# A change to a kernel

A Trainium2 kernel in raw Bass. Each change is traced through the code before it is run; then its result is given, and at the end why.

## The inputs

From the reference program:

~~~python
D_MODEL = 1024
BATCH = 1
SEQ = 256
DEPTH = 2
N_EVEN = (DEPTH + 1) // 2
N_ODD = DEPTH // 2
MIX_WIDTH = D_MODEL
HEAD_DIM = 64
GMLP_GROUPS = 4
GMLP_CHUNK = 128
GMLP_DIM = MIX_WIDTH // 2 // GMLP_GROUPS
GMLP_WIDTH = GMLP_GROUPS * GMLP_DIM
MOBA_HEADS = (MIX_WIDTH // 2) // HEAD_DIM
MOBA_WIDTH = MOBA_HEADS * HEAD_DIM
MOBA_BLOCK = 256
MOBA_TOPK = 3
MOBA_Q_BLOCK = 64
ROPE_THETA = 500000.0
ROPE_DIM = HEAD_DIM // 4
SB_HEADS = MIX_WIDTH // HEAD_DIM
SB_Q_BLOCK = 128
PEER_HEADS = 8
PEER_NKEYS = 128
PEER_NEXPERTS = PEER_NKEYS * PEER_NKEYS
PEER_DKEY = 256
PEER_TOPK = 16
PEER_TOKEN_CHUNK = 128
EVEN_IN = 2 * GMLP_WIDTH + 3 * MOBA_WIDTH
ODD_IN = 3 * SB_HEADS * HEAD_DIM
EPS = 1e-6
kernel_name = "hybrid_gmlp_moba_stickbreak_peer"
_drawn_inputs = setup_inputs
def setup_inputs(seed: int = 0) -> dict:
    key = jax.random.key(seed)
    ks = jax.random.split(key, 20)
    nrm = jax.random.normal
    f32 = jnp.float32
    D = D_MODEL
    return {
        "x": nrm(ks[0], (BATCH, SEQ, D), f32),
        "c": nrm(ks[1], (BATCH, D), f32),
        "w_mod": nrm(ks[2], (DEPTH, D, 6 * D), f32) * (0.5 * D ** -0.5),
        "b_mod": nrm(ks[3], (DEPTH, 6 * D), f32) * 0.02,
        "norm_mix": 1.0 + 0.02 * nrm(ks[4], (DEPTH, D), f32),
        "norm_ffn": 1.0 + 0.02 * nrm(ks[5], (DEPTH, D), f32),
        "even_w_in": nrm(ks[6], (N_EVEN, D, EVEN_IN), f32) * D ** -0.5,
        "gmlp_v_gain": 1.0 + 0.02 * nrm(ks[7], (N_EVEN, GMLP_GROUPS, GMLP_DIM), f32),
        "gmlp_w_s": nrm(ks[8], (N_EVEN, GMLP_GROUPS, GMLP_CHUNK, GMLP_CHUNK), f32) * GMLP_CHUNK ** -0.5,
        "gmlp_b_s": 1.0 + 0.02 * nrm(ks[9], (N_EVEN, GMLP_GROUPS, GMLP_CHUNK), f32),
        "moba_q_gain": 1.0 + 0.02 * nrm(ks[10], (N_EVEN, HEAD_DIM), f32),
        "moba_k_gain": 1.0 + 0.02 * nrm(ks[11], (N_EVEN, HEAD_DIM), f32),
        "even_w_out": nrm(ks[12], (N_EVEN, MIX_WIDTH, D), f32) * MIX_WIDTH ** -0.5,
        "odd_w_in": nrm(ks[13], (N_ODD, D, ODD_IN), f32) * D ** -0.5,
        "odd_w_out": nrm(ks[14], (N_ODD, MIX_WIDTH, D), f32) * MIX_WIDTH ** -0.5,
        "peer_w_q": nrm(ks[15], (DEPTH, D, PEER_HEADS * PEER_DKEY), f32) * D ** -0.5,
        "peer_subkeys": nrm(ks[16], (DEPTH, PEER_HEADS, 2, PEER_NKEYS, PEER_DKEY // 2), f32) * (PEER_DKEY // 2) ** -0.5,
        "peer_u": nrm(ks[17], (DEPTH, PEER_NEXPERTS, D), f32) * D ** -0.5,
        "peer_v": nrm(ks[18], (DEPTH, PEER_NEXPERTS, D), f32),
    }
def setup_inputs(seed=0):
    import zlib
    import numpy as np
    out = dict(_drawn_inputs(seed))
    spreads = {}
    factors = {'gmlp_v_gain': 4.157, 'gmlp_b_s': 3.329, 'moba_q_gain': 5.358, 'moba_k_gain': 5.675}
    for name, (base, spread) in spreads.items():
        noise = np.random.default_rng([zlib.crc32(name.encode()), seed]).standard_normal(out[name].shape)
        drawn = base * np.exp(spread * noise) if base else spread * noise
        out[name] = __import__('jax').numpy.asarray(drawn.astype(out[name].dtype))
    for name, factor in factors.items():
        out[name] = (out[name] * factor).astype(out[name].dtype)
    return out
~~~

## The kernel

This version passes the check below. Parts that the changes do not touch are left out, as marked.

~~~python
from contextlib import ExitStack
import numpy as np
import concourse.bass as bass
from concourse import mybir
D, T, P = 1024, 256, 128
C = D // P
TT = T // P
HEADS, TOPK, NKEYS = 8, 16, 128
SLOTS = HEADS * TOPK
MODC = 6 * C
HALF = NKEYS // 2
GROUP, STEP = 4, 8
STEPS = T // STEP
EVEN_T, ODD_T, OUT_T, WQ_T = 20, 24, 8, 16
GM = 4
LAYERS = 2
ROPE_HALF, HEAD = 8, 64
EPS = 1e-6
NEG = -1e30
RAW = 4
MOD_FIRST, MOD_MIX, MOD_WQ, MOD_D, MOD_ALL = 8, 12, 4, 12, LAYERS * MODC // 2
BEFORE_D = MOD_FIRST + MOD_MIX + MOD_WQ
BEFORE_MIX1 = BEFORE_D + MOD_D
AHEAD = 5
def projection_order(l):
    order = []
    if l == 0:
        order += [(half, g) for g in range(GM // 2) for half in ("ga", "gb")] + [("u", g) for g in range(GM)]
    for d in range(2 if l == 0 else 4):
        order += [("va", d), ("vb", d), ("q", 2 * d), ("k", 2 * d), ("q", 2 * d + 1), ("k", 2 * d + 1)]
    return order
class Count:
    def __init__(self):
        self.n = 0
    def add(self, k=1):
        self.n += k
        return self.n
class Body:
    def __init__(self, eng, sem):
        self.eng, self.sem, self.n = eng, sem, 0
    def seq(self, ins):
        self.n += 1
        ins.then_inc(self.sem, 1)
        self.wait()
    def go(self, ins):
        self.n += 1
        ins.then_inc(self.sem, 1)
    def wait(self, back=0):
        self.eng.wait_ge(self.sem, self.n - back)
    def end(self):
        self.eng.sem_clear(self.sem)
        self.n = 0
class Tile:
    def __init__(self, first, dyn=0):
        self.st, self.dyn = first, dyn
        self.slot, self.pair = first % RAW, first % 2
    def count(self, k=0):
        return self.st + k + self.dyn
    def loaded(self):
        return 16 * (self.st // RAW + 1) + (16 // RAW) * self.dyn
    def has(self, k):
        return self.st >= k or not isinstance(self.dyn, int)
def program(nc, A, O):
    f32, f32r, u32, bf16 = mybir.dt.float32, mybir.dt.float32r, mybir.dt.uint32, mybir.dt.bfloat16
    ALU, ACT, AX = mybir.AluOpType, mybir.ActivationFunctionType, mybir.AxisListType
    ctx = ExitStack()
    with ctx:
        def sb(name, shape, dt=f32):
            return ctx.enter_context(nc.sbuf_tensor(name, shape, dt))
        def sem(name):
            return ctx.enter_context(nc.semaphore(name))
# ... lines 72 to 84 left out
        kept_c = nc.dram_tensor("kept_c", (1, D), f32, kind="Internal").ap()
# ... lines 86 to 92 left out
        small = sb("small", [P, 64])
# ... lines 94 to 113 left out
        yT = low(C, T)
# ... lines 115 to 120 left out
        qk_raw, qk, vbuf = high(2, 2, T), high(2, 2, T), high(2, 2, TT, P)
        sqqk, rstd, qn, rot = high(2, T), high(2, T), high(2, T), high(2, T)
        st_, pr, aT = high(2, 384), high(2, 384), high(2, 384)
        blk64, rotM, ropeC, ropeS = high(P), high(P), high(T), high(T)
# ... lines 125 to 128 left out
        AFTER_NORM = NKEYS * T // 2 + 2 * C * T + 2 * T
# ... lines 130 to 144 left out
        bank = [ctx.enter_context(nc.psum_tensor(f"bank{b}", [P, 512], f32)) for b in range(8)]
        def stream_bank(t):
            return bank[4 + t.slot][:, 0:T]
        def norm_bank(k):
            return bank[0 if k == 2 else 2]
# ... lines 150 to 155 left out
        act_evac = sem("act_evac")
# ... lines 157 to 164 left out
        qsq, qss, qsd, qn_ready, qrot, qk_ready = (sem(n) for n in (
            "qsq", "qss", "qsd", "qn_ready", "qrot", "qk_ready"))
        z_ready, s_sub, s_exp, p_ready, pT_ready, a_ready, yp_ready, y_ready = (sem(n) for n in (
            "z_ready", "s_sub", "s_exp", "p_ready", "pT_ready", "a_ready", "yp_ready", "y_ready"))
        z_ln, sp_ready, cum_ready = sem("z_ln"), sem("sp_ready"), sem("cum_ready")
        cur_ready, cur_used, picks_ready, keys_done = (sem(n) for n in (
# ... lines 171 to 173 left out
        y_copied, yT_ready, out_done = sem("y_copied"), sem("yT_ready"), sem("out_done")
        base, acts = [], []
        n = a = 0
        for l in range(LAYERS):
            b, ae = {}, {}
            for name, tiles, by in (("proj", EVEN_T if l == 0 else ODD_T, "a"), ("out", OUT_T, "d"),
                                    ("wq", WQ_T, "a"), ("u", NKEYS, "a"), ("v", NKEYS, "")):
                b[name], ae[name] = n, a
                n += tiles
                a += tiles if by == "a" else 0
            base.append(b)
            acts.append(ae)
        SRC = [{"proj": A["even_in"], "out": A["even_out"]}, {"proj": A["odd_in"], "out": A["odd_out"]}]
        MHI = 2 * C + 1
        block = ctx.enter_context(nc.Block())
        @block.sync
        def _(sp):
            def load(t, src):
                if t.has(RAW):
                    sp.wait_ge(lo_done, t.count(1 - RAW))
                sp.dma_start(raw[:, t.slot, :], src).then_inc(raw_in[t.slot], 16)
            def load_all(src, first, count, body=RAW):
                with sp.Fori(0, count // body) as i:
                    for s in range(body):
                        load(Tile(first + s, i * body), src[i * body + s])
            sp.dma_start(cact, A["c"].broadcast_to([P, D])).then_inc(c_in, 16)
            def load_mod(q):
                if q >= 4:
                    sp.wait_ge(mod_used, 2 * (q - 3))
                sp.dma_start(modw[:, q % 4, :, :], A["w_mod"][q]).then_inc(mod_first_in[q % 4], 16)
# ... lines 204 to 237 left out
        def _(pool):
            def load_mod(q, dyn=0):
                pool.wait_ge(mod_used, 2 * (q - 3 + dyn))
                pool.dma_start(modw[:, q % 4, :, :], A["w_mod"][q + dyn]).then_inc(mod_in[q % 4], 16)
# ... lines 242 to 266 left out
            pool.wait_ge(c_ready, 1)
            pool.tensor_copy(small[:, 48:49], ones[:, 0:1]).then_inc(keys_done, 1)
            pool.dma_start(kept_c, cact[0:1, :]).then_inc(c_kept, 16)
            with pool.Fori(0, (MOD_MIX + MOD_WQ) // 4) as i:
# ... lines 271 to 274 left out
            pool.wait_ge(c_kept, 16)
            pool.dma_start(cact, kept_c.broadcast_to([P, D])).then_inc(c_back, 16)
            with pool.Fori(0, (MOD_ALL - BEFORE_D) // 4) as i:
                for s in range(4):
# ... lines 279 to 281 left out
        def _(act):
            own = Count()
            def hi(t):
                act.wait_ge(raw_in[t.slot], t.loaded())
                if t.has(2):
                    act.wait_ge(tile_done, t.count(-1))
                act.activation(whi[:, t.pair, :], raw[:, t.slot, :], ACT.Copy).then_inc(hi_done, 1)
            def evac(t, out, func=ACT.Copy, scale=1.0, h=None):
                act.wait_ge(tile_done, t.count(1))
                src = stream_bank(t)
                if h is not None:
                    src = bank[4 + t.slot][:, :].rearrange("p (a b) -> p a b", a=TT)[:, :, P * h:P * (h + 1)]
                act.activation(out, src, func, scale=scale).then_inc(act_evac, 1)
            def square(k, c):
                if k:
                    act.wait_ge(x_ready, 8 * (k - 1) + c + 1)
                act.activation(sq[:, c, :], xT[:, c, :], ACT.Square).then_inc(sq_ready, 1)
            def power(out, src, scale, done):
                act.activation(out, src, ACT.Ln, bias=eps[:, 0:1], scale=scale).then_inc(act_own, 1)
                act.wait_ge(act_own, own.add())
                act.activation(out, out, ACT.Exp, scale=-0.5).then_inc(done, 1)
            def norm(l, w):
                k, sh = 2 * l + w, 3 * C * w
                act.preload_act_table_set("natural_log_exp_and_others")
                for s in range(2):
                    hi(Tile(base[l]["wq" if w else "proj"] + s))
                act.wait_ge(ss_ready, k + 1)
                power(rs, norm_bank(k)[:, 0:T], 1.0 / D, rs_ready)
                for c in range(C):
                    act.wait_ge(h_ready, 8 * k + c + 1)
                    act.activation(mhi[:, c, :], hf[:, c, :], ACT.Identity,
                                   bias=modv[:, l, sh + c:sh + c + 1]).then_inc(mhi_ready, 1)
            act.preload_act_table_set("natural_log_exp_and_others")
            act.wait_ge(c_in, 16)
            act.activation(junk, cact, ACT.Exp, scale=-1.0).then_inc(act_own, 1)
            act.wait_ge(act_own, own.add())
            act.activation(junk, junk, ACT.Ln, bias=1.0).then_inc(act_own, 1)
            act.wait_ge(act_own, own.add())
            act.activation(junk, junk, ACT.Exp, scale=-1.0).then_inc(exp_c, 1)
            act.wait_ge(const_in, 16 * 6)
# ... lines 322 to 324 left out
            for l in range(LAYERS):
# ... lines 326 to 333 left out
                for kind, k in projection_order(l):
# ... lines 335 to 342 left out
                    else:
                        to, r = (qk_raw if l == 0 else qk), "qk".index(kind)
                        outs.append([(to[:, k % 2, r, :], ACT.Copy, 0.125 if l and kind == "q" else 1.0, None)])
                def step(s):
                    if 2 <= s < len(outs):
                        hi(Tile(pj + s))
                    if 2 <= s < len(outs) + 2:
                        kind, k = projection_order(l)[s - 2]
                        done = k - 1 if kind in ("q", "k") else 2 * k - 2 if kind == "vb" else 0
                        if done > 0:
                            act.wait_ge(y_ready, 4 * l + done)
                        for out, func, scale, h in outs[s - 2]:
                            evac(Tile(pj + s - 2), out, func, scale, h)
                for s in range(first + AHEAD):
                    step(s)
                    if l == 0 and s == 6:
                        act.wait_ge(gvar, 1)
                        power(small[:, 16:24], small[:, 8:16], 1.0 / P, gsd)
                act.preload_act_table_set("natural_log_exp_and_others")
                for p in range(pairs):
                    s, e = first + 3 * p + AHEAD, 4 * l + p + 1
                    step(s)
                    if l == 0:
                        act.wait_ge(act_evac, acts[0]["proj"] + s - 1 - p % 2)
                        act.activation(sqqk, qk_raw[:, p % 2, :, :], ACT.Square).then_inc(qsq, 1)
                        step(s + 1)
                        act.wait_ge(qss, p + 1)
                        power(rstd.rearrange("p a b -> p (a b)"), bank[3][:, :], 1.0 / HEAD, qsd)
                        step(s + 2)
                        act.wait_ge(s_sub, e)
                        act.activation(pr, st_, ACT.Exp, scale=0.125).then_inc(s_exp, 1)
                        for h in range(2):
                            act.wait_ge(pT_ready, 2 * p + h + 1)
                            act.activation(aT[:, h, :], bank[h][:, 0:384], ACT.Copy).then_inc(a_ready, 1)
                    else:
                        step(s + 1)
                        act.wait_ge(z_ready, e)
                        for h in range(2):
                            ins = act.activation(pr[:, h, :], bank[h][:, 0:384], ACT.Abs)
                        ins.then_inc(act_own, 1)
                        act.wait_ge(act_own, own.add())
                        act.activation(pr, pr, ACT.Exp, scale=-1.0).then_inc(act_own, 1)
                        act.wait_ge(act_own, own.add())
                        act.activation(pr, pr, ACT.Ln, bias=1.0).then_inc(z_ln, 1)
                        step(s + 2)
                        for h in range(2):
                            act.wait_ge(cum_ready, 2 * p + h + 1)
                            act.activation(aT[:, h, :], bank[h][:, 0:384], ACT.Exp).then_inc(a_ready, 1)
                    act.wait_ge(yp_ready, e)
                    c = (GM if l == 0 else 0) + p
                    act.activation(yT[:, c, :], bank[2][:, 0:T], ACT.Copy).then_inc(y_ready, 1)
                act.wait_ge(y_ready, 4 * l + pairs)
                if l == 0:
                    act.wait_ge(ya_ready, 1)
                act.activation(mhi[:, :, :], yT, ACT.Copy).then_inc(mhi_ready, 1)
                for s in range(OUT_T):
                    hi(Tile(b["out"] + s))
                    if s >= 4:
                        square(2 * l + 1, s - 4)
                for c in range(4, C):
                    square(2 * l + 1, c)
                norm(l, 1)
                def wq(s, dyn, lag=True):
                    if lag:
                        hi(Tile(b["wq"] + s, dyn))
                        evac(Tile(b["wq"] + s - 2, dyn), qT[:, s - 2 + dyn, :])
# ... lines 409 to 415 left out
                for h in range(HEADS):
                    act.wait_ge(sc_ready, HEADS * l + h + 1)
                    act.activation(scores[:, h, :, :, :].rearrange("p a b c -> p (a b c)"), bank[h % 4][:, :],
                                   ACT.Copy).then_inc(sc_used, 1)
                def u_step(s, dyn, lag=True):
                    hi(Tile(b["u"] + s, dyn))
                    if lag:
                        evac(Tile(b["u"] + s - 2, dyn), arena[:, bass.ds((s - 2) * T + dyn * T, T)],
                             ACT.Gelu_apprx_tanh)
                def next_head(h):
                    act.wait_ge(cur_used, HEADS * l + h)
                    act.activation(cur, scores[:, bass.ds(h, 1), :, :, :].squeeze(1), ACT.Copy).then_inc(cur_ready, 1)
                act.wait_ge(sc_used, HEADS * (l + 1))
                act.activation(cur, scores[:, 0, :, :, :], ACT.Copy).then_inc(cur_ready, 1)
                for s in range(8):
                    u_step(s, 0, s >= 2)
# ... lines 432 to 443 left out
                for half in range(2):
                    with act.Fori(half * HALF // 4, (half + 1) * HALF // 4) as i:
                        for s in range(4):
# ... lines 447 to 450 left out
                            act.activation(ghi[:, t.pair, :], arena[:, bass.ds(s * T + i * (4 * T), T)],
                                           ACT.Copy).then_inc(ghi_done, 1)
                            hi(t)
                act.wait_ge(tile_done, b["v"] + NKEYS)
                for k in range(4):
                    act.activation(ysb[:, k // 2, 512 * (k % 2):512 * (k % 2) + 512], bank[4 + k][:, :],
                                   ACT.Copy).then_inc(y_copied, 1)
        @block.vector
        def _(dve):
            own = Count()
            def seq(ins):
                ins.then_inc(dve_own, 1)
                dve.wait_ge(dve_own, own.add())
            def lo(t):
                dve.wait_ge(hi_done, t.count(1))
                dve.tensor_tensor(wlo[:, t.pair, :], raw[:, t.slot, :], whi[:, t.pair, :].bitcast(f32),
                                  ALU.subtract).then_inc(lo_done, 1)
            def mod_rows(q, col, dyn=0, rows=(0, 1)):
                if q < MOD_FIRST:
                    dve.wait_ge(mod_first_in[q % 4], 16 * (q // 4 + 1))
                elif rows[0] == 0:
                    dve.wait_ge(mod_in[q % 4], 16 * ((q - MOD_FIRST) // 4 + 1) + 4 * dyn)
                for r in rows:
                    if q or r:
                        dve.wait_ge(mod_used, 2 * (q + dyn) + r)
                    dve.scalar_tensor_tensor(junk, modw[:, q % 4, r, :], 1.0, cact, ALU.mult, ALU.mult,
                                             accum_out=col[:, r:r + 1]).then_inc(mod_used, 1)
            def mod_add(a, b_, src):
                seq(dve.tensor_tensor(modv[:, :, :].rearrange("p a b -> p (a b)")[:, a:b_], src[:, a:b_],
                                      bmod[:, :, :].rearrange("p a b -> p (a b)")[:, a:b_], ALU.add))
            def mod_col(q):
                return modt[:, 2 * q:2 * q + 2]
            def norm(l, w):
# ... lines 484 to 491 left out
                for half in range(2):
                    cs = range(4 * half, 4 * half + 4)
                    for c in cs:
                        dve.scalar_tensor_tensor(hf[:, c, :], xT[:, c, :], gainA[:, c:c + 1], rs, ALU.mult,
                                                 ALU.mult).then_inc(h_ready, 1)
                    for c in cs:
                        dve.wait_ge(mhi_ready, MHI * l + (C + 1) * w + c + 1)
# ... lines 499 to 501 left out
            dve.wait_ge(exp_c, 1)
            dve.tensor_tensor(cact, cact, junk, ALU.mult).then_inc(c_ready, 1)
            dve.wait_ge(c_ready, 1)
            for q in range(MOD_FIRST):
                if q == 4:
                    dve.wait_ge(const_in, 16 * 6)
                    dve.tensor_scalar(eps[:, :], ones[:, 0:1], EPS, None, ALU.mult).then_inc(eps_ready, 1)
                mod_rows(q, mod_col(q))
            dve.wait_ge(mod_used, 2 * MOD_FIRST)
            mod_add(0, 2 * C, modt)
            for l in range(LAYERS):
# ... lines 513 to 516 left out
                mods = list(range(MOD_FIRST, MOD_FIRST + MOD_MIX) if l == 0 else range(BEFORE_MIX1, MOD_ALL))
                def step(s):
                    if 2 <= s < (EVEN_T if l == 0 else ODD_T):
                        lo(Tile(pj + s))
                    if l == 0 and s < 8 + AHEAD and s in range(2, 13, 2):
                        mod_next()
                def mod_next():
                    if mods:
                        q = mods.pop(0)
                        mod_rows(q, mod_col(q))
                if l == 0:
                    dve.wait_ge(mix_in, MIX0)
                    seq(dve.tensor_tensor(wsT, wsT, gmask.unsqueeze(1).broadcast_to([P, GM, P]), ALU.mult))
                    for s in range(6):
                        step(s)
                    dve.wait_ge(act_evac, 4)
                    gvf = gv.rearrange("p a b c -> p (a b) c")
                    seq(dve.tensor_tensor(gsq, gvf, gvf, ALU.mult))
                    dve.tensor_reduce(small[:, 8:16], gsq, AX.X, ALU.add).then_inc(gvar, 1)
                    step(6)
                    step(7)
                    dve.wait_ge(gsd, 1)
                    seq(dve.tensor_tensor(vn.rearrange("p a b c -> p (a b) c"), gvf,
                                          small[:, 16:24].unsqueeze(2).broadcast_to([P, 8, P]), ALU.mult))
                    dve.tensor_tensor(vn, vn, vg.unsqueeze(1).broadcast_to([P, TT, GM, P]),
                                      ALU.mult).then_inc(vn_ready, 1)
                    step(8)
                    step(9)
                    dve.wait_ge(mixed, 1)
                    dve.wait_ge(act_evac, 8)
                    for g in range(GM):
                        m = bank[g // 2][:, T * (g % 2):T * (g % 2) + T].rearrange("p (a b) -> p a b", a=TT)
                        y = yT[:, g, :].rearrange("p (a b) -> p a b", a=TT)
                        seq(dve.tensor_tensor(y, m, bs[:, g, :].unsqueeze(1).broadcast_to([P, TT, P]), ALU.add))
                        ins = dve.tensor_tensor(yT[:, g, :], yT[:, g, :], uT[:, g, :], ALU.mult)
                    ins.then_inc(ya_ready, 1)
                    for s in range(10, 8 + AHEAD):
                        step(s)
                else:
                    for s in range(AHEAD):
                        step(s)
                first = 8 if l == 0 else 0
                for p in range(pairs):
                    s, e = first + 3 * p + AHEAD, 4 * l + p + 1
                    step(s)
                    if l == 0:
                        step(s + 1)
                        dve.wait_ge(qsd, p + 1)
                        for r in range(2):
                            ins = dve.scalar_tensor_tensor(qn[:, r, :], qk_raw[:, p % 2, r, :], small[:, r:r + 1],
                                                           rstd[:, r, :], ALU.mult, ALU.mult)
                        ins.then_inc(qn_ready, 1)
                        dve.wait_ge(qn_ready, p + 1)
                        seq(dve.tensor_tensor(qk[:, p % 2, :, :], qn, ropeC.unsqueeze(1).broadcast_to([P, 2, T]),
                                              ALU.mult))
                        dve.wait_ge(qrot, p + 1)
                        seq(dve.tensor_tensor(rot, bank[2][:, :].rearrange("p (a b) -> p a b", a=2),
                                              ropeS.unsqueeze(1).broadcast_to([P, 2, T]), ALU.mult))
                        dve.tensor_tensor(qk[:, p % 2, :, :], qk[:, p % 2, :, :], rot, ALU.add).then_inc(qk_ready, 1)
                        step(s + 2)
                        mx, rsum = small[:, 32:36], small[:, 36:40]
                        SEG = ((0, P), (P, 384))
                        dve.wait_ge(z_ready, e)
                        for h in range(2):
                            for k, (f, g) in enumerate(SEG):
                                seq(dve.tensor_reduce(mx[:, 2 * h + k:2 * h + k + 1], bank[h][:, f:g], AX.X, ALU.max))
                        for h in range(2):
                            for k, (f, g) in enumerate(SEG):
                                ins = dve.tensor_scalar(st_[:, h, f:g], bank[h][:, f:g],
                                                        mx[:, 2 * h + k:2 * h + k + 1], None, ALU.subtract)
                        ins.then_inc(s_sub, 1)
                        mod_next()
                        dve.wait_ge(s_exp, e)
                        for k, (f, g) in enumerate(SEG):
                            seq(dve.tensor_reduce(rsum[:, 2 * k:2 * k + 2], pr[:, :, f:g], AX.X, ALU.add))
                        seq(dve.reciprocal(rsum, rsum))
                        for h in range(2):
                            for k, (f, g) in enumerate(SEG):
                                ins = dve.tensor_scalar(pr[:, h, f:g], pr[:, h, f:g], rsum[:, 2 * k + h:2 * k + h + 1],
                                                        None, ALU.mult)
                        ins.then_inc(p_ready, 1)
                        mod_next()
                    else:
                        step(s + 1)
                        dve.wait_ge(z_ln, p + 1)
                        for h in range(2):
                            dve.scalar_tensor_tensor(st_[:, h, :], bank[h][:, 0:384], 0.0, pr[:, h, :], ALU.max,
                                                     ALU.add).then_inc(sp_ready, 1)
                        step(s + 2)
                        mod_next()
                        mod_next()
                assert not mods
                upto = MOD_FIRST + MOD_MIX if l == 0 else MOD_ALL
                dve.wait_ge(mod_used, 2 * upto)
                mod_add(2 * (MOD_FIRST if l == 0 else BEFORE_MIX1), 2 * upto, modt)
                dve.wait_ge(mhi_ready, MHI * l + C + 1)
                dve.tensor_tensor(mlo[:, :, :], yT, mhi[:, :, :].bitcast(f32), ALU.subtract).then_inc(m_ready, 1)
                for s in range(OUT_T + 2):
                    if s < OUT_T:
                        lo(Tile(b["out"] + s))
                    if s >= 2:
                        t, c = Tile(b["out"] + s - 2), s - 2
                        dve.wait_ge(tile_done, t.count(1))
                        dve.scalar_tensor_tensor(xT[:, c, :], stream_bank(t), modv[:, l, 2 * C + c:2 * C + c + 1],
                                                 xT[:, c, :], ALU.mult, ALU.add).then_inc(x_ready, 1)
                norm(l, 1)
                if l == 0:
# ... lines 624 to 640 left out
                    def lists(op, items, used=None):
                        n = len(items)
                        for k, item in enumerate(items):
                            body.wait(n - 1 if n <= body.n else 0)
                            ins = op(*item)
                            ins.then_inc(used, 1) if used is not None and k == n - 1 else body.go(ins)
                    def top8(c1, c2, top, idx):
                        return dve.max(top[:, 0:8], c1)
                    def drop8(c1, c2, top, idx):
                        return dve.match_replace(c2, top[:, 0:8], c1, -3e38)
                    def place8(c1, c2, top, idx):
                        return dve.max_index(idx[:, 0:8], top[:, 0:8], c1)
                    def next8(c1, c2, top, idx):
                        return dve.max(top[:, 8:16], c2)
                    def place16(c1, c2, top, idx):
                        return dve.max_index(idx[:, 8:16], top[:, 8:16], c2)
# ... lines 657 to 707 left out
                dve.tensor_tensor(bestS, bestS, ssum.unsqueeze(3).broadcast_to(bshape),
                                  ALU.mult).then_inc(gates_ready, 1)
                dve.wait_ge(routeT, l + 1)
                seq(dve.tensor_copy(slotI[:, 0:T], bank[2][:, 0:T]))
# ... lines 712 to 718 left out
                def first_keys(k, dyn=0):
                    if k >= 2 or not isinstance(dyn, int):
                        dve.wait_ge(w_done, 128 * l + 2 * (k - 1) + 2 * dyn)
                    t0 = STEP * (k if k <= STEPS else k - STEPS) + STEP * dyn
                    shape = [P, NKEYS, STEP]
                    dve.tensor_tensor(oneI[:, k % 2, :, :], iota8[:, :, :],
                                      slotI[:, bass.ds(t0, STEP)].unsqueeze(1).broadcast_to(shape),
                                      ALU.is_equal).then_inc(oneI_done, 1)
                def second_keys(k, dyn, half):
                    n = STEPS * (2 * l + half) + k
                    if n or not isinstance(dyn, int):
                        dve.wait_ge(gJ_done, 3 * n + 3 * dyn)
                    shape = [P, HALF, STEP]
                    row = route[:, 0, bass.ds(STEP * k + STEP * dyn, STEP)].unsqueeze(1).broadcast_to(shape)
                    body.go(dve.tensor_tensor(isJ[:, :, :], iota8[:, HALF * half:HALF * (half + 1), :], row,
                                              ALU.is_equal))
                def gated(k, dyn, half):
                    n = STEPS * (2 * l + half) + k
                    body.wait()
                    if n >= 2 or not isinstance(dyn, int):
                        dve.wait_ge(w_done, 2 * (n - 1) + 2 * dyn)
                    for part in range(3):
                        g = route[:, 1 + part, bass.ds(STEP * k + STEP * dyn, STEP)]
                        dve.tensor_tensor(gJ[:, k % 2, part, :, :], isJ[:, :, :],
                                          g.unsqueeze(1).broadcast_to([P, HALF, STEP]), ALU.mult).then_inc(gJ_done, 1)
                def weigh(g, dyn, half):
                    total = l * 128 + 64 * half + g
                    dve.wait_ge(w_done, total + 1 + dyn)
                    t0 = g * GROUP + GROUP * dyn
                    part = arena[:, HALF * T * half:HALF * T * (half + 1)].rearrange("p (j t) -> p t j", t=T)
                    part = part[:, bass.ds(t0, GROUP), :]
                    w = bank[total % 2][:, 0:GROUP * HALF].rearrange("p (t j) -> p t j", t=GROUP)
                    dve.tensor_tensor(part, w, part, ALU.mult).then_inc(w_used, 1)
                def body_b(i, first):
                    for s in range(4):
                        if s % 2 == 0:
# ... lines 755 to 760 left out
                        if first and s == 1:
                            dve.wait_ge(act_evac, acts[l]["u"] + HALF)
                        if not (first and s == 0):
                            weigh(s - 1, 4 * i, 0)
# ... lines 765 to 769 left out
                def g_lo(t, j):
                    dve.wait_ge(ghi_done, j + 1)
                    dve.tensor_tensor(glo[:, t.pair, :], arena[:, bass.ds((j - 128 * l) * T, T)],
                                      ghi[:, t.pair, :].bitcast(f32), ALU.subtract).then_inc(glo_done, 1)
                def body_c(i, first):
                    for s in range(4):
                        t = Tile(b["v"] + s, 4 * i)
# ... lines 777 to 786 left out
                        if first and s == 1:
                            dve.wait_ge(act_evac, acts[l]["u"] + NKEYS)
                        if not (first and s == 0):
                            weigh(s - 1, 4 * i, 1)
# ... lines 791 to 795 left out
                def body_d(dyn, between=lambda s: None):
                    for s in range(16):
                        t = Tile(b["v"] + HALF + s, dyn)
                        g_lo(t, 128 * l + HALF + s + dyn)
                        lo(t)
                        between(s)
# ... lines 802 to 814 left out
                for c in range(C):
                    if c % 2 == 0:
                        dve.wait_ge(yT_ready, 4 * l + c // 2 + 1)
                    dve.scalar_tensor_tensor(xT[:, c, :], bank[c // 2][:, T * (c % 2):T * (c % 2) + T],
                                             modv[:, l, 5 * C + c:5 * C + c + 1], xT[:, c, :], ALU.mult,
                                             ALU.add).then_inc(x_ready, 1)
        @block.tensor
        def _(pe):
# ... lines 823 to 852 left out
            def sum_square(k, c):
                pe.wait_ge(sq_ready, 8 * k + max(c + 1, 2))
                ins = pe.matmul(norm_bank(k)[:, 0:T], ones[:, :], sq[:, c, :], start=c == 0, stop=c == C - 1)
                if c == C - 1:
                    ins.then_inc(ss_ready, 1)
            pe.wait_ge(const_in, 16 * 6)
            for l in range(LAYERS):
# ... lines 860 to 867 left out
                pairs = 4 if l == 0 else 8
                def step(s):
                    if s >= tiles:
                        return
                    kind = projection_order(l)[s][0]
                    next_bank = kind in ("ga", "va")
                    if s + next_bank >= 4:
                        pe.wait_ge(act_evac, ae + s + next_bank - 3)
                    if kind in ("ga", "gb", "va", "vb"):
                        if s < 2:
                            pe.wait_ge(m_ready, 5 * l + s + 1)
                        wide_weights(Tile(pj + s), int(kind[1] == "b"))
                    else:
                        weights(Tile(pj + s))
                for s in range(first + AHEAD):
                    step(s)
                    if l == 0 and s == 9:
                        pe.wait_ge(vn_ready, 1)
                        for g in range(GM):
                            for a in range(TT):
                                at = T * (g % 2) + a * P
                                ins = pe.matmul(bank[g // 2][:, at:at + P], vn[:, a, g, :], wsT[:, g, :],
                                                start=True, stop=True)
                        ins.then_inc(mixed, 1)
                pe.wait_ge(mix_in, MIX1 if l else MIX0)
                for p in range(pairs):
                    s, e = first + 3 * p + AHEAD, 4 * l + p + 1
                    q, k, v = qk[:, p % 2, 0, :], qk[:, p % 2, 1, :], vbuf[:, (p // 2) % 2, p % 2, :, :]
                    heads = [slice(HEAD * h, HEAD * (h + 1)) for h in range(2)]
                    step(s)
                    if l == 0:
                        pe.wait_ge(qsq, p + 1)
                        if p:
                            pe.wait_ge(qsd, p)
                        for r in range(2):
                            ins = pe.matmul(bank[3][:, r * T:(r + 1) * T], blk64, sqqk[:, r, :],
                                            start=True, stop=True)
                        ins.then_inc(qss, 1)
                        step(s + 1)
                        pe.wait_ge(qn_ready, p + 1)
                        if p:
                            pe.wait_ge(y_ready, p)
                        for r in range(2):
                            ins = pe.matmul(bank[2][:, r * T:(r + 1) * T], rotM, qn[:, r, :], start=True, stop=True)
                        ins.then_inc(qrot, 1)
                        pe.wait_ge(qk_ready, p + 1)
                        if p == 0:
                            pe.wait_ge(ya_ready, 1)
                        else:
                            pe.wait_ge(a_ready, 2 * p)
                        for h, hd in enumerate(heads):
                            z = bank[h]
                            pe.matmul(z[:, 0:P], q[hd, 0:P], k[hd, 0:P], start=True, stop=False,
                                      skip_group_check=True)
                            pe.matmul(z[:, 0:P], ident[:, :], maskQK, start=False, stop=False,
                                      skip_group_check=True)
                            pe.matmul(z[:, P:384], q[hd, P:T], k[hd, :], start=False, stop=False,
                                      skip_group_check=True)
                            ins = pe.matmul(z[:, T:384], ident[:, :], maskQK, start=False, stop=True,
                                            skip_group_check=True)
                        ins.then_inc(z_ready, 1)
                        step(s + 2)
                        pe.wait_ge(p_ready, p + 1)
                        for h in range(2):
                            for r in range(3):
                                ins = pe.transpose(bank[h][:, r * P:(r + 1) * P], pr[:, h, r * P:(r + 1) * P],
                                                   ident[:, :])
                            ins.then_inc(pT_ready, 1)
                    else:
                        pe.wait_ge(act_evac, ae + s - 1 - p % 2)
                        pe.wait_ge(a_ready, 2 * (e - 1))
                        for h, hd in enumerate(heads):
                            z = bank[h]
                            pe.matmul(z[:, 0:T], k[hd, 0:P], q[hd, :], start=True, stop=False,
                                      skip_group_check=True)
                            pe.matmul(z[:, 0:P], ident[:, :], maskKQ, start=False, stop=False,
                                      skip_group_check=True)
                            pe.matmul(z[:, T:384], k[hd, P:T], q[hd, P:T], start=False, stop=False,
                                      skip_group_check=True)
                            ins = pe.matmul(z[:, T:384], ident[:, :], maskKQ, start=False, stop=True,
                                            skip_group_check=True)
                        ins.then_inc(z_ready, 1)
                        step(s + 1)
                        for h in range(2):
                            z, sp_ = bank[h], st_[:, h, :]
                            pe.wait_ge(sp_ready, 2 * p + h + 1)
                            pe.matmul(z[:, 0:T], negU, sp_[:, 0:T], start=False, stop=False, skip_group_check=True)
                            pe.matmul(z[:, P:T], negones, sp_[:, T:384], start=False, stop=False,
                                      skip_group_check=True)
                            pe.matmul(z[:, T:384], negU, sp_[:, T:384], start=False, stop=True,
                                      skip_group_check=True).then_inc(cum_ready, 1)
                        step(s + 2)
                    pe.wait_ge(y_ready, e - 1) if e > 1 else None
                    for h, hd in enumerate(heads):
                        pe.wait_ge(a_ready, 2 * (e - 1) + h + 1)
                        yo = bank[2]
                        pe.matmul(yo[hd, 0:T], v[:, 0, hd], aT[:, h, 0:T], start=True, stop=False,
                                  skip_group_check=True)
                        ins = pe.matmul(yo[hd, P:T], v[:, 1, hd], aT[:, h, T:384], start=False, stop=True,
                                        skip_group_check=True)
                    ins.then_inc(yp_ready, 1)
                pe.wait_ge(m_ready, 5 * l + 3)
                for s in range(OUT_T):
                    if s >= 4:
                        pe.wait_ge(x_ready, 16 * l + s - 3)
                    weights(Tile(b["out"] + s))
                    if s >= 6:
                        sum_square(2 * l + 1, 2 * (s - 6))
# ... lines 976 to 978 left out
                def ring(name, s, dyn, halves=None):
                    pe.wait_ge(act_evac, acts[l][name] + s - 3 + dyn)
                    weights(Tile(b[name] + s, dyn), halves)
                for s in range(4):
                    ring("wq", s, 0, None if s else 5 * l + 4)
                with pe.Fori(1, WQ_T // 4) as i:
                    for s in range(4):
                        ring("wq", s, 4 * i)
                pe.wait_ge(act_evac, acts[l]["u"])
                pe.wait_ge(subk_in, 16 * (l + 1))
                for h in range(HEADS):
# ... lines 990 to 1025 left out
                def body_b(i):
                    for s in range(4):
                        ring("u", HALF + s, 4 * i)
                        onehot_product(s, 4 * i, 0, 2 * i)
# ... lines 1030 to 1032 left out
                def v_tile(s, dyn, start=False, stop=False):
# ... lines 1034 to 1048 left out
                    for a in range(TT):
                        for h in range(2):
                            ins = pe.matmul(bank[4 + 2 * a + h][:, :], ghi[:, t.pair, ts_[a]],
                                            wlo[:, t.pair, vs[h]], start=False, stop=stop, skip_group_check=True)
                    return ins.then_inc(tile_done, 1)
                def body_c(i, start):
                    for s in range(4):
                        v_tile(s, 4 * i, start and s == 0)
                        onehot_product(s, 4 * i, 1, 2 * i)
                pe.wait_ge(act_evac, acts[l]["u"] + NKEYS)
                body_c(0, True)
                with pe.Fori(1, 16) as i:
# ... lines 1061 to 1077 left out
def constants():
# ... lines 1079 to 1085 left out
    rot = np.zeros((P, P), f)
# ... lines 1087 to 1091 left out
    return {
        "ident": ident, "ones": np.ones((P, P), f), "iota": np.tile(r.astype(f), (P, 1)),
# ... lines 1094 to 1100 left out
def kernel(**inputs):
# ... lines 1102 to 1105 left out
    def tiles(w):
        return pack(w.reshape(C, P, -1, P).transpose(2, 1, 0, 3)).reshape(-1, P, D)
    def ordered(w, l, starts):
        out = []
        for kind, k in projection_order(l):
            if kind in ("ga", "gb", "va", "vb"):
                at = starts[kind[0]] + 2 * P * k
                half = w[D // 2 * (kind[1] == "b"):, at:at + 2 * P][:D // 2]
                out.append(half.reshape(C // 2, P, 2 * P).transpose(1, 0, 2).reshape(P, D))
            else:
                at = starts[kind] + P * k
                out.append(tiles(w[:, at:at + P])[0])
        return np.stack(out)
# ... lines 1119 to 1139 left out
    A = {n: nc.dram_tensor(f"in_{n}", a.shape, mybir.dt.float32, kind="ExternalInput").ap() for n, a in data.items()}
    O = {"y": nc.dram_tensor("out_y", (P, C, T), mybir.dt.float32, kind="ExternalOutput").ap()}
# ... lines 1142 to 1146 left out
~~~

## The check

Each version is built for the chip and then run in the instruction-level simulator with its race detector on. The run must end, and the outputs must be finite and agree with the reference within bounds. A version can fail by a data race, a semaphore race, a deadlock, NaN or inf, wrong values, a read of memory that it has not written, or a refusal by the build. The simulator fills memory that was never written with NaN and refuses most reads of bytes that still belong to an earlier tile.

## Change 1, to the kernel above

~~~diff
--- before.py
+++ after.py
@@ -21,7 +21,7 @@
 MOD_FIRST, MOD_MIX, MOD_WQ, MOD_D, MOD_ALL = 8, 12, 4, 12, LAYERS * MODC // 2
 BEFORE_D = MOD_FIRST + MOD_MIX + MOD_WQ
 BEFORE_MIX1 = BEFORE_D + MOD_D
-AHEAD = 5
+AHEAD = 6
 def projection_order(l):
     order = []
     if l == 0:
@@ -359,18 +359,25 @@
                         act.wait_ge(gvar, 1)
                         power(small[:, 16:24], small[:, 8:16], 1.0 / P, gsd)
                 act.preload_act_table_set("natural_log_exp_and_others")
+                def qk_norm(p, s):
+                    act.wait_ge(act_evac, acts[0]["proj"] + s - 1)
+                    act.activation(sqqk, qk_raw[:, p % 2, :, :], ACT.Square).then_inc(qsq, 1)
+                    act.wait_ge(qss, p + 1)
+                    if p:
+                        act.wait_ge(qn_ready, p)
+                    power(rstd.rearrange("p a b -> p (a b)"), bank[3][:, :], 1.0 / HEAD, qsd)
+                if l == 0:
+                    qk_norm(0, first + AHEAD - 1)
                 for p in range(pairs):
                     s, e = first + 3 * p + AHEAD, 4 * l + p + 1
                     step(s)
                     if l == 0:
-                        act.wait_ge(act_evac, acts[0]["proj"] + s - 1 - p % 2)
-                        act.activation(sqqk, qk_raw[:, p % 2, :, :], ACT.Square).then_inc(qsq, 1)
                         step(s + 1)
-                        act.wait_ge(qss, p + 1)
-                        power(rstd.rearrange("p a b -> p (a b)"), bank[3][:, :], 1.0 / HEAD, qsd)
-                        step(s + 2)
                         act.wait_ge(s_sub, e)
                         act.activation(pr, st_, ACT.Exp, scale=0.125).then_inc(s_exp, 1)
+                        step(s + 2)
+                        if p + 1 < pairs:
+                            qk_norm(p + 1, min(s + 2, len(outs) + 1))
                         for h in range(2):
                             act.wait_ge(pT_ready, 2 * p + h + 1)
                             act.activation(aT[:, h, :], bank[h][:, 0:384], ACT.Copy).then_inc(a_ready, 1)
@@ -390,7 +397,7 @@
                             act.activation(aT[:, h, :], bank[h][:, 0:384], ACT.Exp).then_inc(a_ready, 1)
                     act.wait_ge(yp_ready, e)
                     c = (GM if l == 0 else 0) + p
-                    act.activation(yT[:, c, :], bank[2][:, 0:T], ACT.Copy).then_inc(y_ready, 1)
+                    act.activation(yT[:, c, :], bank[2 if l else 0][:, 0:T], ACT.Copy).then_inc(y_ready, 1)
                 act.wait_ge(y_ready, 4 * l + pairs)
                 if l == 0:
                     act.wait_ge(ya_ready, 1)
@@ -555,25 +562,27 @@
                 else:
                     for s in range(AHEAD):
                         step(s)
+                def qk_norm(p):
+                    dve.wait_ge(qsd, p + 1)
+                    for r in range(2):
+                        ins = dve.scalar_tensor_tensor(qn[:, r, :], qk_raw[:, p % 2, r, :], small[:, r:r + 1],
+                                                       rstd[:, r, :], ALU.mult, ALU.mult)
+                    ins.then_inc(qn_ready, 1)
+                    dve.wait_ge(qn_ready, p + 1)
+                    seq(dve.tensor_tensor(qk[:, p % 2, :, :], qn, ropeC.unsqueeze(1).broadcast_to([P, 2, T]),
+                                          ALU.mult))
+                    dve.wait_ge(qrot, p + 1)
+                    seq(dve.tensor_tensor(rot, bank[2][:, :].rearrange("p (a b) -> p a b", a=2),
+                                          ropeS.unsqueeze(1).broadcast_to([P, 2, T]), ALU.mult))
+                    dve.tensor_tensor(qk[:, p % 2, :, :], qk[:, p % 2, :, :], rot, ALU.add).then_inc(qk_ready, 1)
                 first = 8 if l == 0 else 0
+                if l == 0:
+                    qk_norm(0)
                 for p in range(pairs):
                     s, e = first + 3 * p + AHEAD, 4 * l + p + 1
                     step(s)
                     if l == 0:
                         step(s + 1)
-                        dve.wait_ge(qsd, p + 1)
-                        for r in range(2):
-                            ins = dve.scalar_tensor_tensor(qn[:, r, :], qk_raw[:, p % 2, r, :], small[:, r:r + 1],
-                                                           rstd[:, r, :], ALU.mult, ALU.mult)
-                        ins.then_inc(qn_ready, 1)
-                        dve.wait_ge(qn_ready, p + 1)
-                        seq(dve.tensor_tensor(qk[:, p % 2, :, :], qn, ropeC.unsqueeze(1).broadcast_to([P, 2, T]),
-                                              ALU.mult))
-                        dve.wait_ge(qrot, p + 1)
-                        seq(dve.tensor_tensor(rot, bank[2][:, :].rearrange("p (a b) -> p a b", a=2),
-                                              ropeS.unsqueeze(1).broadcast_to([P, 2, T]), ALU.mult))
-                        dve.tensor_tensor(qk[:, p % 2, :, :], qk[:, p % 2, :, :], rot, ALU.add).then_inc(qk_ready, 1)
-                        step(s + 2)
                         mx, rsum = small[:, 32:36], small[:, 36:40]
                         SEG = ((0, P), (P, 384))
                         dve.wait_ge(z_ready, e)
@@ -585,7 +594,7 @@
                                 ins = dve.tensor_scalar(st_[:, h, f:g], bank[h][:, f:g],
                                                         mx[:, 2 * h + k:2 * h + k + 1], None, ALU.subtract)
                         ins.then_inc(s_sub, 1)
-                        mod_next()
+                        step(s + 2)
                         dve.wait_ge(s_exp, e)
                         for k, (f, g) in enumerate(SEG):
                             seq(dve.tensor_reduce(rsum[:, 2 * k:2 * k + 2], pr[:, :, f:g], AX.X, ALU.add))
@@ -595,6 +604,9 @@
                                 ins = dve.tensor_scalar(pr[:, h, f:g], pr[:, h, f:g], rsum[:, 2 * k + h:2 * k + h + 1],
                                                         None, ALU.mult)
                         ins.then_inc(p_ready, 1)
+                        if p + 1 < pairs:
+                            qk_norm(p + 1)
+                        mod_next()
                         mod_next()
                     else:
                         step(s + 1)
@@ -890,31 +902,35 @@
                                                 start=True, stop=True)
                         ins.then_inc(mixed, 1)
                 pe.wait_ge(mix_in, MIX1 if l else MIX0)
+                def qk_sums(p):
+                    pe.wait_ge(qsq, p + 1)
+                    if p:
+                        pe.wait_ge(qsd, p)
+                    for r in range(2):
+                        ins = pe.matmul(bank[3][:, r * T:(r + 1) * T], blk64, sqqk[:, r, :], start=True, stop=True)
+                    ins.then_inc(qss, 1)
+                def qk_rotated(p):
+                    pe.wait_ge(qn_ready, p + 1)
+                    if p:
+                        pe.wait_ge(qk_ready, p)
+                    for r in range(2):
+                        ins = pe.matmul(bank[2][:, r * T:(r + 1) * T], rotM, qn[:, r, :], start=True, stop=True)
+                    ins.then_inc(qrot, 1)
+                if l == 0:
+                    qk_sums(0)
+                    qk_rotated(0)
                 for p in range(pairs):
                     s, e = first + 3 * p + AHEAD, 4 * l + p + 1
                     q, k, v = qk[:, p % 2, 0, :], qk[:, p % 2, 1, :], vbuf[:, (p // 2) % 2, p % 2, :, :]
                     heads = [slice(HEAD * h, HEAD * (h + 1)) for h in range(2)]
                     step(s)
                     if l == 0:
-                        pe.wait_ge(qsq, p + 1)
-                        if p:
-                            pe.wait_ge(qsd, p)
-                        for r in range(2):
-                            ins = pe.matmul(bank[3][:, r * T:(r + 1) * T], blk64, sqqk[:, r, :],
-                                            start=True, stop=True)
-                        ins.then_inc(qss, 1)
-                        step(s + 1)
-                        pe.wait_ge(qn_ready, p + 1)
-                        if p:
-                            pe.wait_ge(y_ready, p)
-                        for r in range(2):
-                            ins = pe.matmul(bank[2][:, r * T:(r + 1) * T], rotM, qn[:, r, :], start=True, stop=True)
-                        ins.then_inc(qrot, 1)
                         pe.wait_ge(qk_ready, p + 1)
                         if p == 0:
                             pe.wait_ge(ya_ready, 1)
                         else:
                             pe.wait_ge(a_ready, 2 * p)
+                            pe.wait_ge(y_ready, p)
                         for h, hd in enumerate(heads):
                             z = bank[h]
                             pe.matmul(z[:, 0:P], q[hd, 0:P], k[hd, 0:P], start=True, stop=False,
@@ -926,15 +942,20 @@
                             ins = pe.matmul(z[:, T:384], ident[:, :], maskQK, start=False, stop=True,
                                             skip_group_check=True)
                         ins.then_inc(z_ready, 1)
+                        step(s + 1)
                         step(s + 2)
+                        if p + 1 < pairs:
+                            qk_sums(p + 1)
                         pe.wait_ge(p_ready, p + 1)
                         for h in range(2):
                             for r in range(3):
                                 ins = pe.transpose(bank[h][:, r * P:(r + 1) * P], pr[:, h, r * P:(r + 1) * P],
                                                    ident[:, :])
                             ins.then_inc(pT_ready, 1)
+                        if p + 1 < pairs:
+                            qk_rotated(p + 1)
                     else:
-                        pe.wait_ge(act_evac, ae + s - 1 - p % 2)
+                        pe.wait_ge(act_evac, ae + s - 2)
                         pe.wait_ge(a_ready, 2 * (e - 1))
                         for h, hd in enumerate(heads):
                             z = bank[h]
@@ -960,7 +981,7 @@
                     pe.wait_ge(y_ready, e - 1) if e > 1 else None
                     for h, hd in enumerate(heads):
                         pe.wait_ge(a_ready, 2 * (e - 1) + h + 1)
-                        yo = bank[2]
+                        yo = bank[2 if l else 0]
                         pe.matmul(yo[hd, 0:T], v[:, 0, hd], aT[:, h, 0:T], start=True, stop=False,
                                   skip_group_check=True)
                         ins = pe.matmul(yo[hd, P:T], v[:, 1, hd], aT[:, h, T:384], start=False, stop=True,
~~~

### Trace

1. The hunks, in order.
 - `AHEAD` 5 to 6: shifts every `s = first + 3 * p + AHEAD` on ACT, DVE and PE.
 - ACT: new `qk_norm(p, s)` (`act_evac`, `qsq`, `qss`, `qn_ready`, `qsd`; `sqqk`, `rstd`, bank 3), called once before the pair loop and then for pair p+1 inside it; `step(s + 2)` moves after the Exp.
 - ACT: layer 0's output copy reads bank 0 instead of bank 2.
 - DVE: `qk_norm(p)` is pulled out (`qn`, `qk`, `rot`, bank 2) and run one pair ahead; `step(s + 2)` and one `mod_next` move.
 - PE: `qk_sums` (bank 3) and `qk_rotated` (bank 2) run one pair ahead; `y_ready` now guards the score banks.
 - PE: layer 1's `act_evac` wait becomes `ae + s - 2`.
 - PE: `yo` is bank 0 in layer 0.

2. Tile numbering in layer 0, from `projection_order(0)`: 0 ga0, 1 gb0, 2 ga1, 3 gb1, 4 to 7 u, 8 va0, 9 vb0, 10 q0, 11 k0, 12 q1, 13 k1, 14 va1, 15 vb1, 16 q2, 17 k2, 18 q3, 19 k3. ACT's `step(s)` evacuates tile s-2. `range(first + AHEAD)` is now 0 to 13, so the prologue evacuates tiles 0 to 11. Pair loop: p=0 has s=14, p=1 has 17, p=2 has 20, p=3 has 23.

3. How many `act_evac` increments does each tile give? q, k and u tiles are one each, on the evidence of `outs.append([...])` and the wait for 8 before `uT` is read. The lines that fill `outs` for ga/gb/va/vb are left out, so their counts have to come from what is printed.
 - `ordered` gives the "a" tile the first D/2 rows of the weight and the "b" tile the second D/2, so a va tile alone is a partial sum.
 - PE has `next_bank = kind in ("ga", "va")` and waits for `ae + s + next_bank - 3`: va targets the following slot's bank, which is vb's.
 - `evac` reads `bank[4 + t.slot]` and picks column half `h`, so the finished bank is read through vb's slot, in two halves.
 - Of va and vb, only "vb" has a `y_ready` guard (`2 * k - 2 if kind == "vb"`), so of the two only vb writes `vbuf`.
 - `acts` advances by one per tile, 20 for layer 0, and the wq ring waits on that base. With 4 a-tiles and 4 b-tiles, 20 is met by zero for "a" and two for "b".
 - Tile 19 reuses vb1's slot 3 and waits for 19-3=16, the count after both vb1 halves.
 So va adds 0 and vb adds 2.

4. Running count on ACT: after tile 3: 4 (DVE's wait for 4 agrees); after tile 7: 8; tile 8: 8; tile 9: 10; tile 10: 11; tile 11: 12. The new `qk_norm(0, 13)` waits for 13-1=12. Met.

5. Prologue chain for pair 0: ACT squares `qk_raw[0]`, `qsq`=1; PE `qk_sums(0)` writes bank 3, `qss`=1; ACT `power`, `qsd`=1; DVE writes `qn`, `qn_ready`=1; PE `qk_rotated(0)` writes bank 2, `qrot`=1; DVE gives `qk_ready`=1. No link asks for a later one, and each engine has finished step 13 first. Closed.

6. Pair p=0, s=14, on ACT. `step(14)` evacuates q1: 13. `step(15)` evacuates k1: 14. `s_sub` arrives: PE issued step 14, whose va wait is 14+1-3=12, then waited `qk_ready` 1 and `ya_ready`, and made `z_ready`=1; DVE did steps 14 and 15 and subtracted. ACT does Exp, `s_exp`=1. `step(16)` runs `hi(16)`, needing `tile_done` 15, which PE's step 14 gives, then treats tile 14, va1, which adds nothing: the count stays 14.

7. Next ACT calls `qk_norm(1, min(16, 21))`, whose first line is `act.wait_ge(act_evac, acts[0]["proj"] + s - 1)`, 15. Can another engine raise `act_evac`? Its only printed increment is in `evac`, on ACT itself, later in the same queue: the next is vb1 in `step(17)`, after this wait. The former line subtracted `p % 2`: with the old s=16 at p=1 it asked for 14, exactly k1's count. The new helper lost that term for odd pairs. ACT waits on an increment it would only make afterwards.

8. What do the others do meanwhile? PE issues tiles 15 and 16 as their operands allow (tile 16 asks for `act_evac` 13), then `qk_sums(1)` waits for `qsq` 2, which ACT makes after its blocked wait. DVE passes `s_exp` 1, raises `p_ready` to 1 and enters `qk_norm(1)`, waiting for `qsd` 2. Neither can release ACT. All three stand still, on every schedule.

9. Do the other calls of the helper agree? Pair 2: `min(19, 21) - 1` = 18, after k2 at 18, met. Pair 3: `min(22, 21) - 1` = 20, met. Only pair 1, where the step just done is a va tile, falls short by one.

10. Layer 1's PE wait, `ae + s - 2`, s=6+3p: p=0 asks 4, k0's count is 4; p=1 asks 7 where k1 needs 6, and ACT's `step(9)` (vb) reaches 8; p=2 asks 10, k2 is tile 9. Covered.

11. Could a race come earlier? `rstd` is rewritten only after `qn_ready` p; `sqqk` after `qss` p, which ACT itself waited for; `qn` after DVE waited `qrot` p; bank 2 after `qk_ready` p; bank 3 after `qsd` p. Bank 0 for `yo` is written after `a_ready` for head 0, and the next scores wait for `y_ready` p. The Trainium skill's PSUM page wants two engines kept apart per bank and quadrant, and these waits do so. No race before the stall.

12. `mod_next` count: six in steps 2 to 12, then two per pair, against 12 entries. Enough for the assert.

13. Weighing: the only fault found is ACT's wait for `act_evac` 15 with the count held at 14 in pair 0's lookahead for pair 1. It rests on the count for va, inferred from several agreeing printed lines, and it is certain once that holds. The forecast is a deadlock in layer 0's first pair.

Verdict before the run: it deadlocks (chance of passing: 5 in 100).

### Result

The version deadlocked.

~~~text
DeadlockException: Deadlock detected!
simulate(): machine quiescent with 9 timeline(s) still parked — deadlock:
  Core 0: ACT waits for an instruction of its own.
  The program has branches, so an instruction said to be still to come may never run.
  Core 0: ACT is stuck at I-936 (Activation, kernel.py:364): act_evac (Sem121) is 14 and must be >= 15. ACT I-952 (Activation, kernel.py:294) would add 1, but comes 9 instructions after this wait, on the same engine; 85 more instructions would add to it.
  Core 0: PL is stuck at I-9509 (FusedRegOps, just before kernel.py:241): mod_used (Sem115) is 28 and must be >= 30. DVE I-2608 (TensorScalarPtr, kernel.py:483) would add 1, but comes 7 instructions after I-2597, where DVE is stuck; 51 more instructions would add to it.
  Core 0: DVE is stuck at I-2597 (TensorScalarPtr, kernel.py:568): qsd (Sem150) is 1 and must be >= 2. ACT I-941 (Activation, kernel.py:302) would add 1, but comes 3 instructions after I-936, where ACT is stuck; 2 more instructions would add to it.
  Core 0: PE is stuck at I-5426 (EventSemaphore, just before kernel.py:910): qsq (Sem148) is 1 and must be >= 2. ACT I-936 (Activation, kernel.py:364) would add 1, but ACT is stuck at it; 2 more instructions would add to it.
  Core 0: SP is stuck at I-9466 (FusedRegOps, just before kernel.py:194): lo_done (Sem119) is 17 and mu
~~~

## Trying a fix

Step 7 found it: ACT at I-936 needs `act_evac` 15, holds 14. Restoring `p % 2` suits pair 1 (14); pair 3 then needs uncapped s=22 (20). Step 10 missed layer 1 pair 7: s=27 asks 25 of 24; the same term mends PE.

~~~diff
--- before.py
+++ after.py
@@ -361,5 +361,5 @@
                 act.preload_act_table_set("natural_log_exp_and_others")
                 def qk_norm(p, s):
-                    act.wait_ge(act_evac, acts[0]["proj"] + s - 1)
+                    act.wait_ge(act_evac, acts[0]["proj"] + s - 1 - p % 2)
                     act.activation(sqqk, qk_raw[:, p % 2, :, :], ACT.Square).then_inc(qsq, 1)
                     act.wait_ge(qss, p + 1)
@@ -378,5 +378,5 @@
                         step(s + 2)
                         if p + 1 < pairs:
-                            qk_norm(p + 1, min(s + 2, len(outs) + 1))
+                            qk_norm(p + 1, s + 2)
                         for h in range(2):
                             act.wait_ge(pT_ready, 2 * p + h + 1)
@@ -956,5 +956,5 @@
                             qk_rotated(p + 1)
                     else:
-                        pe.wait_ge(act_evac, ae + s - 2)
+                        pe.wait_ge(act_evac, ae + s - 2 - p % 2)
                         pe.wait_ge(a_ready, 2 * (e - 1))
                         for h, hd in enumerate(heads):
~~~

Layer 0 now waits for 12, 14, 18 and 20, exactly after k0 to k3. Layer 1 asks 4, 6, 10, 12, 16, 18, 22 and 24, again each pair's k, so no wait exceeds what ACT has queued before it. Lower counts could expose a race only if a k were uncounted, and none is. The remaining risk is likely in left-out buffer layouts or in a fault after the stall; a pass is expected. Chance of passing: 86 in 100.

The patched version passed the check.

The run confirms that the build and simulation pass with all three lines changed, though the patched version was not run on a chip. The patch cures the fault and keeps the one-pair lookahead whole. No hunk ran alone, so PE's term and the uncapped s are supported by the arithmetic only, and that rests on the va and vb counts, which are inferred because the lines that set them are left out. The waits still depend on `AHEAD` through s.

## Why change 1 failed

A wait on a count that only its own engine raises can ask only for increments issued ahead of it. That follows from the queue's order in the code. Formerly `- p % 2` with `AHEAD = 5` made pair 1 ask for 16-1-1=14, just k1's count.

PE's wait in layer 1 has a wider rule: it may ask only for what ACT issues before ACT's own wait for the `z_ready` that PE has yet to raise. The former line gave pair 7 26-1-1=24.

A chip would hang too: the code's order is decisive, and the Trainium skill's PSUM page calls ScalarE's queue strict FIFO.

The trace in hindsight. Step 7 decided it, and the message prints its two counts. Step 3's increments for va and vb were inferred, because the lines that set them are left out; the count of 14 and the distance of nine instructions support them.

Step 10's "Covered" is false: it stopped at pair 2. At pair 7 the asked count passes the total of layer 1's projection tiles, so ACT would wait for `z_ready` while PE waited for ACT. No run showed that second deadlock, because layer 0 stops first; the patched version removes it.

Step 13's "the only fault found" is therefore incomplete: there are two.

To carry over. When a lookahead constant changes, or a wait's count is derived from the loop step, recompute the asked count for every pair, the last included, against the increments that can arrive while the waiting engine stands at that wait, noting tiles that add none.
